# A change to a kernel

A Trainium2 kernel in raw Bass. Each change is traced through the code before it is run; then its result is given, and at the end why.

## The inputs

From the reference program:

~~~python
D_MODEL = 1024
BATCH = 1
SEQ = 1024
DEPTH = 2
GRID_W = 64
CTX_LEN = 256
HEAD_DIM = 64
ATT_WIDTH = D_MODEL // 2
ATT_HEADS = ATT_WIDTH // HEAD_DIM
LRU_WIDTH = D_MODEL // 2
LRU_BLOCKS = 8
LRU_BLOCK = LRU_WIDTH // LRU_BLOCKS
LRU_CONV = 4
LRU_PAD = (2, 1)
LRU_C = 8.0
IN_WIDTH_EVEN = 3 * ATT_WIDTH + 2 * LRU_WIDTH
WIN_ROWS_MAX = 8
WIN_COLS = 16
Q_ROWS = 2
SC_WIDTH = D_MODEL
SC_CONV = 3
SC_PAD = (1, 1)
FFN_HIDDEN = ((8 * D_MODEL + 3 * 256 - 1) // (3 * 256)) * 256
N_EVEN = (DEPTH + 1) // 2
N_ODD = DEPTH // 2
EPS = 1e-6
kernel_name = "hybrid_na_rglru_shortconv_dit"
_drawn_inputs = setup_inputs
def setup_inputs(seed: int = 0) -> dict:
    key = jax.random.key(seed)
    ks = iter(jax.random.split(key, 32))
    D = D_MODEL
    f32 = jnp.float32
    def nrm(shape, s):
        return s * jax.random.normal(next(ks), shape, f32)
    u = jax.random.uniform(next(ks), (N_EVEN, 2, LRU_WIDTH), f32, minval=0.9, maxval=0.999)
    p = u ** (1.0 / LRU_C)
    lam = jnp.log(p) - jnp.log1p(-p)
    return {
        "x": nrm((BATCH, SEQ, D), 1.0),
        "c": nrm((BATCH, D), 1.0),
        "ctx": nrm((BATCH, CTX_LEN, D), 1.0),
        "c_ctx": nrm((D,), 1.0),
        "mod_w": nrm((DEPTH, D, 6 * D), D ** -0.5),
        "mod_b": nrm((DEPTH, 6 * D), 0.02),
        "norm1_g": 1.0 + nrm((DEPTH, D), 0.05),
        "norm2_g": 1.0 + nrm((DEPTH, D), 0.05),
        "ffn_w_gu": nrm((DEPTH, D, 2 * FFN_HIDDEN), D ** -0.5),
        "ffn_w_down": nrm((DEPTH, FFN_HIDDEN, D), FFN_HIDDEN ** -0.5),
        "e_w_in": nrm((N_EVEN, D, IN_WIDTH_EVEN), D ** -0.5),
        "e_w_out": nrm((N_EVEN, ATT_WIDTH + LRU_WIDTH, D), (ATT_WIDTH + LRU_WIDTH) ** -0.5),
        "e_conv_w": nrm((N_EVEN, LRU_CONV, LRU_WIDTH), LRU_CONV ** -0.5),
        "e_conv_b": nrm((N_EVEN, LRU_WIDTH), 0.02),
        "e_lru_wr": nrm((N_EVEN, 2, LRU_BLOCKS, LRU_BLOCK, LRU_BLOCK), LRU_BLOCK ** -0.5),
        "e_lru_br": nrm((N_EVEN, 2, LRU_WIDTH), 0.02),
        "e_lru_wi": nrm((N_EVEN, 2, LRU_BLOCKS, LRU_BLOCK, LRU_BLOCK), LRU_BLOCK ** -0.5),
        "e_lru_bi": nrm((N_EVEN, 2, LRU_WIDTH), 0.02),
        "e_lru_lam": lam,
        "e_rpb": nrm((N_EVEN, ATT_HEADS, 2 * WIN_ROWS_MAX - 1, 2 * WIN_COLS - 1), 0.1),
        "o_w_in": nrm((N_ODD, D, 3 * SC_WIDTH), D ** -0.5),
        "o_conv_w": nrm((N_ODD, SC_CONV, SC_WIDTH), SC_CONV ** -0.5),
        "o_w_out": nrm((N_ODD, SC_WIDTH, D), SC_WIDTH ** -0.5),
        "final_g": 1.0 + nrm((D,), 0.05),
    }
def setup_inputs(seed=0):
    import zlib
    import numpy as np
    out = dict(_drawn_inputs(seed))
    spreads = {}
    factors = {'norm2_g': 2.744, 'e_lru_br': 8.0, 'e_lru_bi': 8.0, 'e_rpb': 8.0}
    for name, (base, spread) in spreads.items():
        noise = np.random.default_rng([zlib.crc32(name.encode()), seed]).standard_normal(out[name].shape)
        drawn = base * np.exp(spread * noise) if base else spread * noise
        out[name] = jnp.asarray(drawn.astype(out[name].dtype))
    for name, factor in factors.items():
        out[name] = (out[name] * factor).astype(out[name].dtype)
    return out
~~~

## The kernel

This version passes the check below. Parts that the changes do not touch are left out, as marked.

~~~python
from contextlib import ExitStack
import concourse.bass as bass
from concourse import mybir
ALU = mybir.AluOpType
ACT = mybir.ActivationFunctionType
AX_X = mybir.AxisListType.X
F32 = mybir.dt.float32
F32R = mybir.dt.float32r
P = 128
EPS = 1e-6
FAR = 1e30
GRID = 64
HALF = 512
UNIT = 1024
class Steps:
    def __init__(self, eng, sem):
        self.eng, self.sem, self.n, self.base = eng, sem, 0, 0
    def run(self, ins):
        ins.then_inc(self.sem, 1)
        self.n += 1
        self.eng.wait_ge(self.sem, self.base + self.n)
    def begin_loop(self, i, per):
        self.start, self.base, self.per = self.n, i * per, per
    def end_loop(self, rounds):
        assert self.n - self.start == self.per, (self.n - self.start, self.per)
        self.n, self.base = self.start + rounds * self.per, 0
def backbone(nc, t):
    x, context, out = t["x"], t["ctx"], t["out"]
    _, SEQ, D = x.shape
    CTX = context.shape[1]
    FT = D // P
    TT = SEQ // P
    CT = CTX // P
    KEYS = CTX + SEQ
    LT = t["e_conv_b"].shape[1] // P
    HID = t["ffn_w_down"].shape[1]
    ROUNDS = HID // (2 * P)
    _, HEADS, NR, NC = t["e_rpb"].shape
    MODS = 6
# ... lines 40 to 42 left out
    with es:
        def sem(name):
            return es.enter_context(nc.semaphore(name))
        def keep(name, shape, dt=F32):
            return es.enter_context(nc.sbuf_tensor(name, shape, dt))
        def at(kb, name, shape, dt=F32):
            with ExitStack() as s:
                if kb:
                    s.enter_context(nc.sbuf_tensor("below_" + name, [P, int(kb * 256)], F32))
                return s.enter_context(nc.sbuf_tensor(name, shape, dt))
        h_spill = nc.dram_tensor("h_spill", (P, FT, SEQ), F32, kind="Internal").ap()
        q_spill = nc.dram_tensor("q_spill", (LT, P, SEQ), F32, kind="Internal").ap()
        k_spill = nc.dram_tensor("k_spill", (LT, P, KEYS), F32, kind="Internal").ap()
        v_spill = nc.dram_tensor("v_spill", (P, TT + CT, LT * P), F32, kind="Internal").ap()
        r_spill = nc.dram_tensor("r_spill", (LT, P, SEQ), F32, kind="Internal").ap()
        PAD = 64
        RPB = HEADS * NR * NC
        rpb_pad = nc.dram_tensor("rpb_pad", (1, PAD + RPB + PAD), F32, kind="Internal").ap()
        rpb_wide = nc.dram_tensor("rpb_wide", (HEADS, NR, GRID, GRID), F32, kind="Internal").ap()
# ... lines 62 to 86 left out
        cond = keep("cond", [P, FT, 2])
        gains = keep("gains", [P, 5, FT])
        half_b = keep("half_b", [P, 16])
        sp2 = keep("sp2", [P, 8])
        sp4 = keep("sp4", [P, 8])
        sp_t = keep("sp_t", [P, 5, 8])
        eps_t = keep("eps_t", [P, 1])
        zero = keep("zero", [P, 1])
        std = keep("std", [P, 2, 4])
        fin_scale = keep("fin_scale", [P, TT])
        h = at(0, "h", [P, FT, SEQ])
        w_hi2 = at(32, "w_hi2", [P, 2, UNIT], F32R)
        w_lo2 = at(40, "w_lo2", [P, 2, UNIT], F32R)
        sq = at(48, "sq", [P, 2, HALF])
        sumsq = at(52, "sumsq", [P, HALF])
        diag = at(54, "diag", [P, 4, P])
        scaled = at(56, "scaled", [P, 2, HALF])
        normed = at(60, "normed", [P, 2, HALF])
        x_in = at(32, "x_in", [P, TT + CT, D])
        ctx_t = at(72, "ctx_t", [P, FT, CTX])
        par_rows = at(80, "par_rows", [124, P])
        b_rows = at(80.5, "b_rows", [96, P])
        zero_row = at(81, "zero_row", [1, PAD])
        hid_hi = at(64, "hid_hi", [P, 2, SEQ], F32R)
        hid_lo = at(72, "hid_lo", [P, 2, SEQ], F32R)
        silu_g = at(80, "silu_g", [P, 2, HALF])
        hid_f = at(84, "hid_f", [P, 2, HALF])
        mod_in_f = at(88, "mod_in_f", [P, 2, UNIT])
        mod_acc_f = at(60, "mod_acc_f", [P, UNIT])
        z_hi = at(64, "z_hi", [P, 2, SEQ], F32R)
        z_lo = at(72, "z_lo", [P, 2, SEQ], F32R)
        cg_sb = at(80, "cg_sb", [P, 2, HALF])
        conv_t = at(84, "conv_t", [P, SEQ])
# ... lines 120 to 136 left out
        EDGE = 14 * GRID
        MID = 10 * GRID
        WIDE = MID + CTX
# ... lines 140 to 151 left out
        bank = es.enter_context(nc.psum_tensor("bank", [P, 8, HALF], F32))
        bank_f = bank[:, :, :].rearrange("p b n -> p (b n)")
        def w_slot(s):
            return (w_hi4[:, s, :], w_lo4[:, s, :]) if s < 4 else (w_hi2[:, s - 4, :], w_lo2[:, s - 4, :])
        U_P = 0
        U_V = U_P + 4 * LT
        U_O = U_V + 4
        U_F0 = U_O + 2 * FT
        U_S = U_F0 + 6 * ROUNDS
        U_F1 = U_S + 4 * FT
        U_END = U_F1 + 6 * ROUNDS
# ... lines 163 to 170 left out
        s_const = sem("constants_ready")
# ... lines 172 to 174 left out
        s_bc, s_scal, s_nhi, s_norm = sem("rstd_spread"), sem("scaled_ready"), sem("normed_hi"), sem("norm_done")
# ... lines 176 to 208 left out
        def alone(eng):
            eng.sem_inc(s_alone, 1)
        NORMS = ([(h, 0, HALF, 0, mods, SH1), (h, 1, HALF, 0, mods, SH1), (ctx_t, 0, CTX, 1, mods_ctx, SH1)]
# ... lines 212 to 215 left out
        N_X, N_CTX, N_F0, N_S, N_F1, N_END = 0, 2, 3, 5, 7, 9
        def cols(n):
            a, half, w, *_ = NORMS[n]
            return slice(half * HALF, half * HALF + w)
        SPREAD = (6, 5, 7) + (6,) * 8
        PAR = dict(n1=0, n2=16, nf=32, conv_w=40, conv_b=56, br=60, bi=68, lam=76, short_w=84, c=108)
        def window(b):
            lo = [min(max(r - 4, 0), SEQ // GRID - 8) for r in (2 * b, 2 * b + 1)]
            return lo[0] * GRID, lo[0] != lo[1]
        V_TILES = TT + CT
        V_ORDER = list(range(TT, V_TILES)) + list(range(TT))
        STEPS = TT * HEADS
        BLOCKS = STEPS // 4
        LABELS = 6
        def slots(b):
            first, count = window(b)[0] // P, 4 + window(b)[1]
            labels = [c if b < 4 else TT - 1 - c for c in range(first, first + count)]
            return {0 if n == LABELS - 1 else n: r for r, n in enumerate(labels)}
        def spans(half):
            out_ = []
            for n in (1, 2, 3, 0, 4, 5):
                c = n if half == 0 else TT - 1 - n
                at_ = [i for i in range(4) for f, wide in (window(4 * half + i),) if f // P <= c < f // P + 4 + wide]
                out_.append((0 if n == LABELS - 1 else n, c, at_[0], at_[-1] + 1))
            return out_[:3] + [(5 + x, TT + x, 0, 4) for x in range(CT)] + out_[3:]
        def block_of(g):
            hd, half = divmod(g, 2)
            return slice(64 * (hd % 2), 64 * (hd % 2) + 64), hd // 2, slice(half * HALF, (half + 1) * HALF)
        def width(s):
            return MID if window(s % TT)[1] else HALF
        GROUPS = ((0, 0), (1, 0), (0, 1), (1, 1), (0, 2), (2, 0), (2, 1), (2, 2), (3, 0), (3, 1))
        def used_p(i, j):
            return s_proj, 10 * i + (5, 4, 8, 10)[j]
        def used_o(j):
            return s_out, j + 1
        def used_f(layer, i, j):
            if j < 4:
                return s_gu, 8 * ROUNDS * layer + 8 * i + 5 + j
            return s_out, OUT_F[layer] + 16 * i + 16
        def used_s(i, j):
            return (s_sg, 12 * i + (3, 4, 6, 9, 10, 12)[j]) if j < 6 else (s_out, OUT_S + 16 * i + 16)
        OUT_F = (2 * FT, 2 * FT + 16 * (ROUNDS + FT // 2))
        OUT_S = 2 * FT + 16 * ROUNDS
        block = es.enter_context(nc.Block())
        @block.sync
        def _(sp):
            w_in, w_out = t["e_w_in"][0], t["e_w_out"][0]
            AW = LT * P
            def load_unit(u, parity, src):
                if not isinstance(u, int) or u >= 2:
                    sp.wait_ge(s_split, u - 1)
                    if not isinstance(u, int):
                        alone(sp)
                dst = raw[:, parity, :]
                if len(src.shape) == 3:
                    dst = dst.rearrange("p (k m) -> p k m", k=src.shape[1])
                sp.dma_start(dst, src).then_inc(s_raw[parity], 16)
            def column_unit(w, col):
                return w[:, bass.ds(col, P)].rearrange("(k p) m -> p k m", p=P)
            r = 0
            for src in (t["norm1_g"].rearrange("l (r c) -> (l r) c", c=P),
# ... lines 277 to 285 left out
                        t["c_ctx"].rearrange("(r c) -> r c", c=P)):
                sp.dma_start(par_rows[r:r + src.shape[0], :], src).then_inc(s_par, 16)
                r += src.shape[0]
            assert r == 124
# ... lines 290 to 300 left out
            for c in range(2):
                for k in range(FT):
                    sp.wait_ge(s_modmm, c * FT + k + 1)
                    sp.dma_start(mod_ring[:, k % 4, :], mod_w[0, c, k]).then_inc(s_mod[k % 4], 16)
            def load_mod(ring, layer, which, n, k):
                sp.wait_ge(s_macc, 8 * n + (k + 1))
                if not isinstance(n, int):
                    alone(sp)
                sp.dma_start(ring[:, k % 2, :], mod_w[layer, bass.ds(which, 1), k].rearrange("a p n -> p (a n)")).then_inc(s_mu[k % 2], 16)
            for head in range(HEADS):
                src = bass.AP(tensor=rpb_pad.tensor, offset=PAD + head * NR * NC + NC // 2, ap=[[NC, NR], [-1, GRID], [1, GRID]])
                if head == 0:
                    sp.wait_ge(s_rpb, 48)
                sp.dma_start(rpb_wide[head], src).then_inc(s_wide, 16)
            def load_gates(i):
                for d in range(2):
                    for g, w in enumerate((t["e_lru_wr"], t["e_lru_wi"])):
                        for a in range(2):
                            sp.dma_start(gate_w[64 * a:64 * a + 64, 2 * d + g, 64 * a:64 * a + 64],
                                         w[0, d, bass.ds(2 * i + a, 1)].rearrange("a p n -> p (a n)")).then_inc(s_gw, 16)
            def load_mod_p(n, k):
                load_mod(mod_in_p, 0, n + 2, n, k)
# ... lines 323 to 337 left out
            def load_bias(head):
                for a in range(2):
                    sp.dma_start(bias_t[64 * a:64 * a + 64, head % 2, 0:EDGE].rearrange("p (j c) -> p j c", c=GRID),
                                 rpb_wide[head, 1 - a:15 - a].rearrange("j c k -> c j k")).then_inc(s_braw, 16)
            def load_head(head):
                pair, hh = divmod(head, 2)
                k_to, q_to = (k_raw0, q_raw0) if head < 2 else (k_raw, q_raw)
                for a in range(2):
                    half = slice(64 * a, 64 * a + 64)
                    sp.dma_start(k_to[half, :], k_spill[pair, 64 * hh:64 * hh + 64, :]).then_inc(s_hraw, 16)
                    sp.dma_start(q_to[half, :], q_spill[pair, 64 * hh:64 * hh + 64, :]).then_inc(s_hraw, 16)
            def load_values(pair):
                sp.dma_start(v_raw[:], v_spill[:, :, pair * P:(pair + 1) * P]).then_inc(s_vraw, 16)
# ... lines 351 to 383 left out
            def ffn_loads(layer, u0, i, mod=None):
                gu, down = t["ffn_w_gu"][layer], t["ffn_w_down"][layer]
                for j, off in enumerate((0, HID, P, HID + P)):
                    load_unit(6 * i + (u0 + j), j % 2, column_unit(gu, i * (2 * P) + off))
                    if mod is not None:
                        for k in (2 * j, 2 * j + 1):
                            load_mod(mod_in_f, 1, mod, mod + LT, k)
                for j in range(2):
                    load_unit(6 * i + (u0 + 4 + j), j % 2, down[bass.ds(i * (2 * P) + j * P, P), :])
# ... lines 393 to 411 left out
        def _(pool):
# ... lines 413 to 422 left out
            def split(u, slot, parity, free=None):
                w_hi, w_lo = w_slot(slot)
                pool.wait_ge(s_raw[parity], 8 * u + (16 - 8 * parity))
                if free is not None:
                    pool.wait_ge(*free)
                nc.gpsimd.tensor_tensor(w_hi, raw[:, parity, :], ones[:, 0:1].to_broadcast([P, UNIT]),
                                        ALU.mult).then_inc(s_hi, 1)
                pool.wait_ge(s_hi, u + 1)
                nc.gpsimd.tensor_tensor(w_lo, raw[:, parity, :], w_hi, ALU.subtract).then_inc(s_split, 1)
            def store_lru(i):
                pool.wait_ge(s_lru, i + 2)
                nc.gpsimd.dma_start(r_spill[i], lru_q[:, 0, 0:SEQ]).then_inc(s_rst, 16)
                pool.wait_ge(s_rst, 16 * (i + 1))
                pool.sem_inc(s_rfree, 1)
            for j in range(4):
                split(j, j, j % 2)
            pool.wait_ge(s_spill, 16)
            pool.wait_ge(s_norm, 8 * (N_CTX + 1))
            nc.gpsimd.memset(gate_w[:], 0.0).then_inc(s_gwz, 1)
            for lo, w in ((0, 2), (CTX + 2, 3), (KEYS + 5, 1)):
# ... lines 443 to 453 left out
            def build_bias(head):
# ... lines 455 to 469 left out
                pool.wait_ge(s_bias, head + 1)
            def high(dst, src, n):
                return nc.gpsimd.tensor_tensor(dst, src, ones[:, 0:1].to_broadcast([P, n]), ALU.mult)
            def split_head(head):
# ... lines 474 to 480 left out
                pool.wait_ge(s_hstep, 3 * head + 2)
                nc.gpsimd.tensor_tensor(k_lo[:, slot, :], k_from[:], k_hi[:, slot, :], ALU.subtract).then_inc(s_hstep, 1)
                pool.wait_ge(s_hstep, 3 * head + 3)
                nc.gpsimd.tensor_tensor(q_st[64:P, slot, :], q_from[64:P, :], q_st[64:P, slot, :], ALU.subtract).then_inc(s_hd, 1)
                pool.wait_ge(s_hd, head + 1)
            def split_values(pair):
                slot = pair % 2
                pool.wait_ge(s_vraw, 16 * (pair + 1))
                if pair >= 2:
                    pool.wait_ge(s_pv, 4 * (pair - 1))
                src, hi, lo = (a.rearrange("p t c -> p (t c)") for a in (v_raw[:, :, :], v_hi[:, slot], v_lo[:, slot]))
                steps.run(high(hi, src, KEYS))
                nc.gpsimd.tensor_tensor(lo, src, hi, ALU.subtract).then_inc(s_vp, 1)
            split_head(0)
            build_bias(0)
# ... lines 496 to 498 left out
            def split_lru(j):
                high(act_hi[:, LT + j, :], r_f[:, j, :], SEQ).then_inc(s_ylh, 1)
                pool.wait_ge(s_ylh, j + 1)
                nc.gpsimd.tensor_tensor(act_lo[:, LT + j, :], r_f[:, j, :], act_hi[:, LT + j, :], ALU.subtract).then_inc(s_yll, 1)
            for head in range(2, HEADS):
                if head % 2 == 0:
# ... lines 505 to 529 left out
        def _(pe):
            def product(dst, w, x_hi, x_lo, first, last):
                w_hi, w_lo = w
                pe.matmul(dst, w_hi, x_hi, start=first, stop=False)
                pe.matmul(dst, w_lo, x_hi, start=False, stop=False)
                return pe.matmul(dst, w_hi, x_lo, start=False, stop=last)
            def columns(dst, slot, a_hi, a_lo, sl, norm=None):
                w_hi, w_lo = w_slot(slot)
                for k in range(FT):
                    if norm is not None:
                        pe.wait_ge(s_norm, 8 * norm + k + 1)
                    w = (w_hi[:, k * P:(k + 1) * P], w_lo[:, k * P:(k + 1) * P])
                    mm = product(dst, w, a_hi[:, k, sl], a_lo[:, k, sl], k == 0, k == FT - 1)
                return mm
            def norm_sum(n):
                pe.wait_ge(s_sum, 8 * (n + 1))
                for j in range(NORMS[n][2] // P):
                    mm = pe.matmul(bank[:, 7, j:j + 1], sumsq[:, j * P:(j + 1) * P], ones[:, 0:1], start=True, stop=True)
                mm.then_inc(s_ss, 1)
            def norm_spread(n):
                pe.wait_ge(s_rstd, n + 1)
                for j in range(NORMS[n][2] // P):
                    mm = pe.matmul(bank[:, SPREAD[n], j * P:(j + 1) * P], ones[:, :], diag[:, j, :], start=True, stop=True)
                mm.then_inc(s_bc, 1)
            def mod_totals(n, acc):
                pe.wait_ge(s_macc, 8 * n + 10)
                for m in range(FT):
                    mm = pe.matmul(bank[:, 7, m:m + 1], acc[:, m * P:(m + 1) * P], ones[:, 0:1], start=True, stop=True)
                mm.then_inc(s_mfin, 1)
# ... lines 559 to 612 left out
            def project_in(i):
                for g, (unit, part) in enumerate(GROUPS):
                    if part == 0:
                        pe.wait_ge(s_split, 4 * i + unit + 1)
                    pe.wait_ge(s_projev, 10 * i + g + 1)
                    if part == 2:
                        mm = columns(bank[:, g % 5, 0:CTX], unit, ctx_hi, ctx_lo, slice(0, CTX), N_CTX)
                    else:
                        mm = columns(bank[:, g % 5, :], unit, act_hi, act_lo, slice(part * HALF, (part + 1) * HALF), part)
                    mm.then_inc(s_proj, 1)
            def gates(i):
                pe.wait_ge(s_conv, i + 2)
                pe.wait_ge(s_gw, i * 128 + 128)
                for g in range(12):
                    lo = (g % 3) * HALF
                    w = min(HALF, KEYS - lo)
                    pe.wait_ge(s_gatev, 12 * i + g + 1)
                    pe.matmul(bank[:, 5 + g % 3, 0:w], gate_w[:, g // 3, :], x_conv[:, lo:lo + w],
                              start=True, stop=True).then_inc(s_gate, 1)
# ... lines 632 to 686 left out
            def inverse_spread(g):
                pe.wait_ge(s_inv, g + 1)
                if g:
                    pe.wait_ge(s_invr, g)
                for j in range(4):
                    mm = pe.matmul(bank[:, 7, j * P:(j + 1) * P], inv[:, 4 * g + j:4 * g + j + 1].to_broadcast([P, P]), ident[:],
                                   start=True, stop=True)
                mm.then_inc(s_spread, 1)
# ... lines 695 to 718 left out
            def project_out(half, m, dst):
                slot = (half * FT + m) % 4
                pe.wait_ge(s_split, U_O + half * FT + m + 1)
                w_hi, w_lo = w_slot(slot)
                sl = slice(half * HALF, (half + 1) * HALF)
                for n in range(FT):
                    k = (n + LT) % FT
                    if half * FT + m == 0 and k == 0:
                        pe.wait_ge(s_yl, BLOCKS)
                    w = (w_hi[:, k * P:(k + 1) * P], w_lo[:, k * P:(k + 1) * P])
                    mm = product(dst, w, act_hi[:, k, sl], act_lo[:, k, sl], n == 0, n == FT - 1)
                return mm
# ... lines 731 to 743 left out
                def down(half, m, dst):
                    if m == 0:
                        pe.wait_ge(s_split, 6 * i + (u0 + 6))
                        pe.wait_ge(s_hid, 4 * i + (q0 + 2 * half + 2))
                    sl = slice(half * HALF, (half + 1) * HALF)
                    for k in range(2):
                        w_hi, w_lo = w_slot(4 + k)
                        w = (w_hi[:, m * P:(m + 1) * P], w_lo[:, m * P:(m + 1) * P])
                        mm = product(dst, w, hid_hi[:, k, sl], hid_lo[:, k, sl], k == 0, k == 1)
                    return mm
# ... lines 754 to 776 left out
                def down(half, m, dst):
                    if m == 0:
                        pe.wait_ge(s_split, 8 * i + (U_S + 8))
                        pe.wait_ge(s_z, 4 * i + half + 3)
                    sl = slice(half * HALF, (half + 1) * HALF)
                    for k in range(2):
                        w_hi, w_lo = w_slot(2 + k)
                        w = (w_hi[:, m * P:(m + 1) * P], w_lo[:, m * P:(m + 1) * P])
                        mm = product(dst, w, z_hi[:, k, sl], z_lo[:, k, sl], k == 0, k == 1)
                    return mm
# ... lines 787 to 816 left out
        def _(act):
            def square(n, f, ready=None):
                src, half, w, *_ = NORMS[n]
                if ready is not None:
                    act.wait_ge(*ready)
                if 8 * n + f >= 2:
                    act.wait_ge(s_sum, 8 * n + f - 1)
                nc.scalar.activation(sq[:, f % 2, 0:w], src[:, f, cols(n)], ACT.Square).then_inc(s_sq, 1)
            def rms(n):
                act.wait_ge(s_ss, n + 1)
                nc.scalar.activation(std[:, 0, 0:NORMS[n][2] // P], bank[:, 7, 0:NORMS[n][2] // P], ACT.Sqrt,
                                     bias=eps_t[:, 0:1], scale=1.0 / D).then_inc(s_sqrt, 1)
            def modulate(n, f):
                _, half, w, gain, shift, which = NORMS[n]
                act.wait_ge(s_scal, 8 * n + f + 1)
                if 8 * n + f >= 2:
                    act.wait_ge(s_norm, 8 * n + f - 1)
                g, b = gains[:, gain, f:f + 1], shift[:, which, f:f + 1]
                nc.scalar.activation(normed[:, f % 2, 0:w], scaled[:, f % 2, 0:w], ACT.Identity, bias=b, scale=g)
                dst = (ctx_hi if n == N_CTX else act_hi)[:, f, cols(n)]
                nc.scalar.activation(dst, scaled[:, f % 2, 0:w], ACT.Identity, bias=b, scale=g).then_inc(s_nhi, 1)
            def norm_pair(n, n0):
                for f in range(FT):
                    square(n, f, (s_hup, n0 + f + 3))
                rms(n)
                for f in range(2):
                    square(n + 1, f, (s_hup, n0 + FT + f + 3))
                for f in range(FT):
                    if n != N_END:
                        modulate(n, f)
                    if f + 2 < FT:
                        square(n + 1, f + 2, (s_hup, n0 + FT + f + 5))
                rms(n + 1)
                if n != N_END:
                    for f in range(FT):
                        modulate(n + 1, f)
# ... lines 853 to 855 left out
            for tt in range(TT + CT):
                src = x[0, tt * P:(tt + 1) * P, :] if tt < TT else context[0, (tt - TT) * P:(tt - TT + 1) * P, :]
                if tt == 2:
                    act.wait_ge(s_par, 16 * 12)
                act.dma_start(x_in[:, tt, :], src).then_inc(s_x[tt], 16)
            act.wait_ge(s_param, 1)
            for j in range(2):
# ... lines 863 to 868 left out
            act.wait_ge(s_xpd, TT + CT)
            act.wait_ge(s_const, 1)
            nc.scalar.activation(sp_t[:, 1, :], sp_t[:, 0, :], ACT.Exp, scale=-1.0).then_inc(s_act, 1)
            act.wait_ge(s_rpb, 48)
            for n in (0, 1, 2):
# ... lines 874 to 880 left out
            act.dma_start(h_spill, h[:, :, :]).then_inc(s_spill, 16)
            act.wait_ge(s_const, 2)
            for n in (0, 1, 2):
                for f in range(FT):
                    modulate(n, f)
            act.wait_ge(s_spill, 16)
            act.wait_ge(s_norm, 8 * (N_CTX + 1))
            act.wait_ge(s_const, 3)
            with act.Fori(0, LT) as i:
                def out_of(g):
                    act.wait_ge(s_proj, 10 * i + g + 1)
                act.wait_ge(s_conv, i + 1)
                for g, (unit, part) in enumerate(GROUPS[:8]):
# ... lines 894 to 902 left out
                    nc.scalar.activation(qk_out[:, o, 0:w], bank[:, g % 5, 0:w], ACT.Copy,
                                         scale=-(64 ** -0.5) if unit == 1 else 1.0).then_inc(s_projev, 1)
                    act.wait_ge(s_projev, 10 * i + (5 + g + 1))
                    alone(act)
# ... lines 907 to 914 left out
                for g in range(12):
# ... lines 916 to 919 left out
                    nc.scalar.activation((lru_i if m % 2 else lru_r)[:, m // 2, lo:lo + w], bank[:, 5 + g % 3, 0:w], ACT.Tanh,
                                         bias=half_b[:, bass.ds(i + (m % 2 * 8 + m // 2 * LT), 1)], scale=0.5).then_inc(s_gatev, 1)
                act.wait_ge(s_gatev, 12 * i + 15)
                act.wait_ge(s_rfree, i + 1)
                alone(act)
                for d in range(2):
                    sp = sp2[:, bass.ds(i + d * LT, 1)]
                    nc.scalar.activation(lru_q[:, d, :], lru_r[:, d, :], ACT.Tanh, bias=sp, scale=sp).then_inc(s_s, 1)
                for d in range(2):
                    sp = sp4[:, bass.ds(i + d * LT, 1)]
                    nc.scalar.activation(lru_r[:, d, :], lru_r[:, d, :], ACT.Exp, bias=sp, scale=sp).then_inc(s_s, 1)
                act.wait_ge(s_s, 4 * i + 4)
                alone(act)
# ... lines 933 to 940 left out
            def exps(s):
                w = width(s) + CTX
                act.wait_ge(s_min, s + 1)
                nc.scalar.activation(probs[s % 3][:, 0:w], probs[s % 3][:, 0:w], ACT.Exp, bias=low_all[:, s:s + 1], scale=-1.0,
                                     accum_out=sums[:, s:s + 1]).then_inc(s_exp, 1)
            def turned_high(s):
                g, i = divmod(s, 4)
                pt, lo = pt_hi[g % 2][:, i], 4 if window(s % TT)[1] else 5
                if s == 4:
                    act.wait_ge(s_vst, 16 * (TT + CT))
                if i == 0 and g >= 2:
                    act.wait_ge(s_pv, g - 1)
                act.wait_ge(s_pt, 2 * s + 1)
                nc.scalar.copy(pt[:, 0:4, :], bank[:, 4, :].rearrange("p (c n) -> p c n", n=P)).then_inc(s_pth, 1)
                act.wait_ge(s_pt, 2 * s + 2)
                nc.scalar.copy(pt[:, lo:7, :], bank[:, 5, (lo - 4) * P:3 * P].rearrange("p (c n) -> p c n", n=P)).then_inc(s_pth, 1)
            def inverse_rows(g):
                rows = block_of(g)[0]
                act.wait_ge(s_spread, g + 1)
                if g:
                    act.wait_ge(s_yf, g)
                nc.scalar.copy(inv_rows[rows, :], bank[rows, 7, :]).then_inc(s_invr, 1)
            def y_high(g):
                act.wait_ge(s_yf, g + 1)
                nc.scalar.copy(act_hi[block_of(g)], y_f[block_of(g)]).then_inc(s_yh, 1)
            for j in range(-1, STEPS + 6):
# ... lines 967 to 972 left out
                if j >= 9 and j % 4 == 1:
                    y_high((j - 9) // 4)
            act.wait_ge(s_const, 4)
            norm_pair(N_F0, 0)
            def ffn_round(layer, i):
                q0 = 4 * ROUNDS * layer
                for q in range(4):
                    half, tile = divmod(q, 2)
                    act.wait_ge(s_gu, 8 * i + (2 * q0 + 2 * q + 1))
                    act.wait_ge(s_hidf, 4 * i + (q0 + q + 1))
                    nc.scalar.activation(silu_g[:, q % 2, :], bank[:, 2 * tile, :], ACT.Silu).then_inc(s_silu, 1)
                    act.wait_ge(s_hidf, 4 * i + (q0 + q + 3))
                    nc.scalar.copy(hid_hi[:, tile, half * HALF:(half + 1) * HALF], hid_f[:, q % 2, :]).then_inc(s_hidh, 1)
            with act.Fori(0, ROUNDS - 1) as i:
                ffn_round(0, i)
            ffn_round(0, ROUNDS - 1)
            act.wait_ge(s_const, 5)
            norm_pair(N_S, OUT_F[0] + 16 * (ROUNDS - 1))
            def short_round(i):
                for tile in range(2):
                    n = 4 * i + 2 * tile
                    for half in range(2):
                        act.wait_ge(s_sg, 12 * i + (6 * tile + 2 * half + 1))
                        nc.scalar.copy(cg_sb[:, half, :], bank[:, 2 * half, :]).then_inc(s_cg, 1)
                    for half in range(2):
                        act.wait_ge(s_zf, n + half + 3)
                        nc.scalar.copy(z_hi[:, tile, half * HALF:(half + 1) * HALF], z_f[:, half, :]).then_inc(s_zh, 1)
# ... lines 1000 to 1007 left out
            for tt in range(TT):
# ... lines 1009 to 1012 left out
                nc.scalar.activation(fin_rows[:, tt % 2, 0:HALF], bank[:, 2 * (tt % 2), :], ACT.Copy,
                                     scale=fin_scale[:, tt:tt + 1]).then_inc(s_fra, 1)
        @block.vector
        def _(dve):
            steps = Steps(dve, s_dve)
            V = nc.vector
            def add_squares(n, f):
                w = NORMS[n][2]
                dve.wait_ge(s_sq, 8 * n + f + 1)
                if f == 0:
                    if n:
                        dve.wait_ge(s_ss, n)
                    V.tensor_copy(sumsq[:, 0:w], sq[:, 0, 0:w]).then_inc(s_sum, 1)
                else:
                    dve.wait_ge(s_sum, 8 * n + f)
                    V.tensor_tensor(sumsq[:, 0:w], sumsq[:, 0:w], sq[:, f % 2, 0:w], ALU.add).then_inc(s_sum, 1)
            def inverse_rms(n):
                dve.wait_ge(s_sqrt, n + 1)
                if 0 < n < N_END:
                    dve.wait_ge(s_bc, n)
                w = NORMS[n][2] // P
                if n >= N_END:
                    V.reciprocal(fin_scale[:, w * (n - N_END):w * (n - N_END + 1)], std[:, 0, 0:w]).then_inc(s_fscale, 1)
                    return
                steps.run(V.reciprocal(std[:, 1, 0:w], std[:, 0, 0:w]))
                for j in range(w):
                    last = V.tensor_scalar(diag[:, j, :], ident[:], std[:, 1, j:j + 1], None, ALU.mult)
                last.then_inc(s_rstd, 1)
            def scale(n, f):
                src, half, w, gain, *_ = NORMS[n]
                dve.wait_ge(s_bc, n + 1)
                if 8 * n + f >= 2:
                    dve.wait_ge(s_nhi, 8 * n + f - 1)
                V.tensor_tensor(scaled[:, f % 2, 0:w], src[:, f, cols(n)], bank[:, SPREAD[n], 0:w], ALU.mult).then_inc(s_scal, 1)
            def low(n, f):
                w = NORMS[n][2]
                dve.wait_ge(s_nhi, 8 * n + f + 1)
                a_hi, a_lo = (ctx_hi, ctx_lo) if n == N_CTX else (act_hi, act_lo)
                V.tensor_tensor(a_lo[:, f, cols(n)], normed[:, f % 2, 0:w], a_hi[:, f, cols(n)], ALU.subtract).then_inc(s_norm, 1)
            def apply_norm(n, between=lambda f: None):
                scale(n, 0)
                scale(n, 1)
                for f in range(FT):
                    low(n, f)
                    if f + 2 < FT:
                        scale(n, f + 2)
                    between(f)
            def update(n0, idx, gate):
                half, m = divmod(idx, FT)
                dve.wait_ge(s_out, n0 + idx + 1)
                dst = h[:, m, half * HALF:(half + 1) * HALF]
                V.scalar_tensor_tensor(out=dst, in0=bank[:, 4 + m % 2, :], scalar=mods[:, gate, m:m + 1], in1=dst,
                                       op0=ALU.mult, op1=ALU.add).then_inc(s_hup, 1)
            def mod_unit(n, k, ring, acc):
                dve.wait_ge(s_mu[k % 2], 64 * n + 16 * (k // 2 + 1))
                if k == 0:
                    dve.wait_ge(s_mfin, n + 1)
                    ins = V.tensor_scalar(acc[:], ring[:, 0, :], cond[:, 0, 0:1], None, ALU.mult)
                else:
                    dve.wait_ge(s_macc, 8 * n + (k + 2))
                    ins = V.scalar_tensor_tensor(out=acc[:], in0=ring[:, k % 2, :], scalar=cond[:, k, 0:1], in1=acc[:],
                                                 op0=ALU.mult, op1=ALU.add)
                ins.then_inc(s_macc, 1)
            def mod_set(n, row):
                dve.wait_ge(s_mfin, n + 2)
                V.tensor_tensor(mods[:, bass.ds(row, 1), :].rearrange("p a f -> p (a f)"), bank[:, 7, 0:FT],
                                mod_bias[:, bass.ds(row, 1), :].rearrange("p a f -> p (a f)"), ALU.add).then_inc(s_mset, 1)
            def set_gains(*sets):
                for k, src, which, g in sets:
                    last = V.scalar_tensor_tensor(out=gains[:, k, :], in0=src[:, which, :], scalar=1.0, in1=par[:, g:g + FT],
                                                  op0=ALU.add, op1=ALU.mult)
                last.then_inc(s_const, 1)
            def last_updates(n0, gate, n):
                for f in range(FT):
# ... lines 1087 to 1098 left out
                def between(f):
                    if f + 3 < FT:
                        update(n0, FT + f + 3, gate)
                    if f + 2 < FT:
                        add_squares(n + 1, f + 2)
# ... lines 1104 to 1122 left out
            lam = par[:, PAR["lam"]:PAR["lam"] + 8]
            steps.run(V.tensor_scalar(sp_t[:, 2, :], lam, -1.0, None, ALU.mult))
            V.tensor_tensor(sp_t[:, 0, :], sp_t[:, 2, :], lam, ALU.max).then_inc(s_const, 1)
            steps.run(V.tensor_scalar(half_b[:], par[:, PAR["br"]:PAR["br"] + 16], 0.5, None, ALU.mult))
            for n in (0, 1, 2):
                for f in range(FT):
                    add_squares(n, f)
                inverse_rms(n)
            for c in range(2):
                dve.wait_ge(s_modt, c + 1)
                summed = bank[:, 4, 2 * c * FT:2 * (c + 1) * FT].rearrange("p (m j) -> p m j", j=2)
                for j, dst in enumerate((mods, mods_ctx)):
                    V.tensor_tensor(dst[:, c, :], summed[:, :, j], mod_bias[:, c, :], ALU.add).then_inc(s_modset, 1)
            dve.wait_ge(s_modset, 2 * 2)
            set_gains((0, mods, SC1, PAR["n1"]), (1, mods_ctx, SC1, PAR["n1"]))
            for n in (0, 1, 2):
                apply_norm(n)
            dve.wait_ge(s_act, 1)
            e, y, y2, acc = (sp_t[:, k, :] for k in (1, 3, 4, 0))
            steps.run(V.tensor_scalar(y2, e, 2.0, None, ALU.add))
            steps.run(V.reciprocal(y, y2))
            steps.run(V.tensor_tensor(y, e, y, ALU.mult))
            steps.run(V.tensor_tensor(y2, y, y, ALU.mult))
            steps.run(V.tensor_scalar(acc, y2, 1.0 / 17, 1.0 / 15, ALU.mult, ALU.add))
            for k in (13, 11, 9, 7, 5, 3, 1):
                steps.run(V.tensor_tensor(acc, acc, y2, ALU.mult))
                steps.run(V.tensor_scalar(acc, acc, 1.0 / k, None, ALU.add))
            steps.run(V.tensor_tensor(acc, acc, y, ALU.mult))
            steps.run(V.tensor_scalar(sp_t[:, 2, :], sp_t[:, 2, :], 0.0, 2.0, ALU.max, ALU.mult))
            steps.run(V.scalar_tensor_tensor(out=sp2[:], in0=acc, scalar=4.0, in1=sp_t[:, 2, :], op0=ALU.mult, op1=ALU.add))
            V.tensor_scalar(sp4[:], sp2[:], -2.0, None, ALU.mult).then_inc(s_const, 1)
            def convolve(i):
                dve.wait_ge(s_projev, 10 * i + 10)
                for j in range(4):
                    w = par[:, bass.ds(i + (PAR["conv_w"] + j * LT), 1)]
                    for part, (src, dst, n) in enumerate(((0, 0, CTX), (CTX + 3, CTX, SEQ))):
                        win, xc = x_pad[:, src + j:src + j + n], x_conv[:, dst:dst + n]
                        if j == 0:
                            ins = V.tensor_scalar(xc, win, w, par[:, bass.ds(i + PAR["conv_b"], 1)], ALU.mult, ALU.add)
                        else:
                            ins = V.scalar_tensor_tensor(out=xc, in0=win, scalar=w, in1=xc, op0=ALU.mult, op1=ALU.add)
                        if part:
                            ins.then_inc(s_conv, 1) if j == 3 else steps.run(ins)
            def recur(i):
                for k in range(2):
                    mod_unit(i, k, mod_in_p, mod_acc_p)
                for d in range(2):
                    R, I, Q = lru_r[:, d, :], lru_i[:, d, :], lru_q[:, d, :]
# ... lines 1171 to 1178 left out
                    else:
                        rev, lat = slice(CTX - 1, None, -1), slice(KEYS - 1, CTX - 1, -1)
                        steps.run(V.tensor_tensor_scan(Q[:, rev], R[:, rev], I[:, rev], 0.0, ALU.mult, ALU.add))
                        steps.run(V.tensor_tensor_scan(Q[:, lat], R[:, lat], I[:, lat], Q[:, 0:1], ALU.mult, ALU.add))
                    for k in range(3 * d + 2, 3 * d + 5):
                        mod_unit(i, k, mod_in_p, mod_acc_p)
                steps.run(V.tensor_tensor(lru_i[:, 0, 0:SEQ], lru_q[:, 0, CTX:], lru_q[:, 1, CTX:], ALU.add))
                dve.wait_ge(s_projev, 10 * i + 15)
                V.scalar_tensor_tensor(out=lru_q[:, 0, 0:SEQ], in0=lru_i[:, 0, 0:SEQ], scalar=0.5, in1=g_gelu[:],
                                       op0=ALU.mult, op1=ALU.mult).then_inc(s_lru, 1)
            dve.wait_ge(s_pad, 3)
            convolve(0)
            recur(0)
            with dve.Fori(1, LT) as i:
                steps.begin_loop(i - 1, 11)
                convolve(i)
                mod_set(i - 1, i + 1)
                recur(i)
            steps.end_loop(LT - 1)
            mod_set(LT - 1, LT + 1)
            dve.wait_ge(s_mset, LT)
            set_gains((2, mods, SC2, PAR["n2"]))
            dve.wait_ge(s_v, V_TILES)
            def logits(s):
                hd, b = divmod(s, TT)
                k0, wide = window(b)
                w = width(s)
                o = 2 * (s % 2) * HALF
                at0 = EDGE if wide else (k0 - 2 * b * GRID) + 6 * GRID
                if s >= 3:
                    dve.wait_ge(s_pt, 2 * (s - 3) + 2)
                if b == 0:
                    dve.wait_ge(s_bias, hd + 1)
                dve.wait_ge(s_sc, s + 1)
                steps.run(V.tensor_tensor_reduce(out=probs[s % 3][:, w:w + CTX], in0=bank_f[:, o + w:o + w + CTX],
                                                 in1=zero[:, 0:1].to_broadcast([P, CTX]), scale=1.0, scalar=FAR, op0=ALU.add,
                                                 op1=ALU.min, accum_out=low_ctx[:, s:s + 1]))
                V.tensor_tensor_reduce(out=probs[s % 3][:, 0:w], in0=bank_f[:, o:o + w], in1=bias_t[:, hd % 2, at0:at0 + w],
                                       scale=1.0, scalar=low_ctx[:, s:s + 1], op0=ALU.add, op1=ALU.min,
                                       accum_out=low_all[:, s:s + 1]).then_inc(s_min, 1)
            def inverse_sums(g):
                dve.wait_ge(s_exp, 4 * g + 4)
                V.reciprocal(inv[:, 4 * g:4 * g + 4], sums[:, 4 * g:4 * g + 4]).then_inc(s_inv, 1)
            def turned_low(s):
                g, i = divmod(s, 4)
                lo = 4 if window(s % TT)[1] else 5
                for n, (part, src) in enumerate(((slice(0, 4), bank[:, 4, :]), (slice(lo, 7), bank[:, 5, (lo - 4) * P:3 * P]))):
                    dve.wait_ge(s_pth, 2 * s + n + 1)
                    V.tensor_tensor(pt_lo[g % 2][:, i, part, :], src.rearrange("p (c n) -> p c n", n=P),
                                    pt_hi[g % 2][:, i, part, :], ALU.subtract).then_inc(s_ptl, 1)
            def y_scaled(g):
                rows, pair, sl = block_of(g)
                dve.wait_ge(s_pv, g + 1)
                dve.wait_ge(s_invr, g + 1)
                V.tensor_tensor(y_f[rows, pair, sl], bank[rows, 6, :], inv_rows[rows, :], ALU.mult).then_inc(s_yf, 1)
            def y_low(g):
                dve.wait_ge(s_yh, g + 1)
                V.tensor_tensor(act_lo[block_of(g)], y_f[block_of(g)], act_hi[block_of(g)], ALU.subtract).then_inc(s_yl, 1)
            for j in range(-2, STEPS + 7):
                if j + 2 < STEPS:
# ... lines 1239 to 1248 left out
            def hidden(layer, i, mod=None):
                q0 = 4 * ROUNDS * layer
                for q in range(4):
# ... lines 1252 to 1256 left out
                    sl = slice(half * HALF, (half + 1) * HALF)
                    V.tensor_tensor(hid_lo[:, tile, sl], hid_f[:, q % 2, :], hid_hi[:, tile, sl], ALU.subtract).then_inc(s_hid, 1)
                    if mod is not None:
                        for k in ((0, 1), (2, 3), (4,), ())[q]:
                            mod_unit(mod, k, mod_in_f, mod_acc_f)
            def ffn(layer, norm):
                first = 0 if layer else MODS
                with dve.Fori(first, ROUNDS - 1) as i:
                    hidden(layer, i)
                    for idx in range(16):
                        update(16 * i + OUT_F[layer], idx, MODS * layer + G2)
                hidden(layer, ROUNDS - 1)
                last_updates(OUT_F[layer] + 16 * (ROUNDS - 1), MODS * layer + G2, norm)
            with dve.Fori(0, MODS) as i:
                hidden(0, i, LT + i)
                for idx in range(16):
                    update(16 * i + OUT_F[0], idx, G2)
                    if idx in (1, 4, 7):
                        mod_unit(i + LT, 5 + idx // 3, mod_in_f, mod_acc_f)
                    if idx == 13:
                        mod_set(i + LT, i + MODS)
            dve.wait_ge(s_mset, LT + MODS)
            set_gains((3, mods, MODS + SC1, PAR["n1"] + FT), (4, mods, MODS + SC2, PAR["n2"] + FT))
            ffn(0, N_S)
            for lo in (0, SEQ + 1):
                V.memset(t_pad[:, lo:lo + 1], 0.0).then_inc(s_tz, 1)
            dve.wait_ge(s_tz, 2)
            def short(i):
                for tile in range(2):
                    n, g = 4 * i + 2 * tile, 12 * i + 6 * tile
                    for half in range(2):
                        dve.wait_ge(s_cg, n + half + 1)
                        dve.wait_ge(s_sg, g + (2 * half + 2))
                        V.tensor_tensor(t_pad[:, 1 + half * HALF:1 + (half + 1) * HALF], cg_sb[:, half, :],
                                        bank[:, 2 * half + 1, :], ALU.mult).then_inc(s_t, 1)
                    dve.wait_ge(s_t, n + 2)
                    for j in range(3):
                        w = par[:, bass.ds(2 * i + (PAR["short_w"] + j * FT + tile), 1)]
                        if j == 0:
                            steps.run(V.tensor_scalar(conv_t[:], t_pad[:, 0:SEQ], w, None, ALU.mult))
                        else:
                            steps.run(V.scalar_tensor_tensor(out=conv_t[:], in0=t_pad[:, j:j + SEQ], scalar=w, in1=conv_t[:],
                                                             op0=ALU.mult, op1=ALU.add))
                    for half in range(2):
                        sl = slice(half * HALF, (half + 1) * HALF)
                        dve.wait_ge(s_sg, g + (5 + half))
                        V.tensor_tensor(z_f[:, half, :], conv_t[:, sl], bank[:, half, :], ALU.mult).then_inc(s_zf, 1)
                        dve.wait_ge(s_zh, n + half + 1)
                        V.tensor_tensor(z_lo[:, tile, sl], z_f[:, half, :], z_hi[:, tile, sl], ALU.subtract).then_inc(s_z, 1)
            with dve.Fori(0, FT // 2 - 1) as i:
                steps.begin_loop(i, 6)
# ... lines 1308 to 1312 left out
            last_updates(OUT_S + 16 * (FT // 2 - 1), MODS + G1, N_F1)
            dve.wait_ge(s_norm, 8 * N_END)
            for f in range(FT):
                last = V.tensor_scalar(gain_diag[:, f, :], ident[:], par[:, PAR["nf"] + f:PAR["nf"] + f + 1], None, ALU.mult)
# ... lines 1317 to 1325 left out
INPUTS = ("x", "c", "ctx", "c_ctx", "mod_w", "mod_b", "norm1_g", "norm2_g", "ffn_w_gu", "ffn_w_down", "e_w_in",
          "e_w_out", "e_conv_w", "e_conv_b", "e_lru_wr", "e_lru_br", "e_lru_wi", "e_lru_bi", "e_lru_lam", "e_rpb",
          "o_w_in", "o_conv_w", "o_w_out", "final_g")
def kernel(**inputs):
# ... lines 1330 to 1334 left out
    for name in INPUTS:
        a = np.ascontiguousarray(inputs[name])
        arrays["in_" + name] = a
        tensors[name] = nc.dram_tensor("in_" + name, a.shape, F32, kind="ExternalInput").ap()
    tensors["out"] = nc.dram_tensor("out", inputs["x"].shape, F32, kind="ExternalOutput").ap()
# ... lines 1340 to 1343 left out
~~~

## The check

Each version is built for the chip and then run in the instruction-level simulator with its race detector on. The run must end, and the outputs must be finite and agree with the reference within bounds. A version can fail by a data race, a semaphore race, a deadlock, NaN or inf, wrong values, a read of memory that it has not written, or a refusal by the build. The simulator fills memory that was never written with NaN and refuses most reads of bytes that still belong to an earlier tile. The race detector takes semaphore waits and drains, with what follows from them, as order. Queue order serves between TensorE's matmuls and transposes, except in the row-tile case below; on another engine it does not order a compute instruction's write after an earlier compute instruction's read, whatever the distance. It also counts as data races, when nothing orders them, two engines on one PSUM bank and 32-partition quadrant, reads included; two matmuls from different row tiles of one tiling mode into one bank and quadrant; and two Pool instructions in which different Q7 cores both read or both write the same 16 partitions, the cores being counted from each operand's start partition. A wait on an engine's compute instruction covers its earlier compute instructions. Most reads of SBUF or PSUM bytes last written under another tensor's name are refused, padding included.

## Change 1, to the kernel above

~~~diff
--- before.py
+++ after.py
@@ -101,7 +101,6 @@
         sumsq = at(52, "sumsq", [P, HALF])
         diag = at(54, "diag", [P, 4, P])
         scaled = at(56, "scaled", [P, 2, HALF])
-        normed = at(60, "normed", [P, 2, HALF])
         x_in = at(32, "x_in", [P, TT + CT, D])
         ctx_t = at(72, "ctx_t", [P, FT, CTX])
         par_rows = at(80, "par_rows", [124, P])
@@ -829,12 +828,8 @@
             def modulate(n, f):
                 _, half, w, gain, shift, which = NORMS[n]
                 act.wait_ge(s_scal, 8 * n + f + 1)
-                if 8 * n + f >= 2:
-                    act.wait_ge(s_norm, 8 * n + f - 1)
-                g, b = gains[:, gain, f:f + 1], shift[:, which, f:f + 1]
-                nc.scalar.activation(normed[:, f % 2, 0:w], scaled[:, f % 2, 0:w], ACT.Identity, bias=b, scale=g)
                 dst = (ctx_hi if n == N_CTX else act_hi)[:, f, cols(n)]
-                nc.scalar.activation(dst, scaled[:, f % 2, 0:w], ACT.Identity, bias=b, scale=g).then_inc(s_nhi, 1)
+                nc.scalar.activation(dst, scaled[:, f % 2, 0:w], ACT.Identity, bias=shift[:, which, f:f + 1]).then_inc(s_nhi, 1)
             def norm_pair(n, n0):
                 for f in range(FT):
                     square(n, f, (s_hup, n0 + f + 3))
@@ -1043,12 +1038,14 @@
                 dve.wait_ge(s_bc, n + 1)
                 if 8 * n + f >= 2:
                     dve.wait_ge(s_nhi, 8 * n + f - 1)
-                V.tensor_tensor(scaled[:, f % 2, 0:w], src[:, f, cols(n)], bank[:, SPREAD[n], 0:w], ALU.mult).then_inc(s_scal, 1)
+                V.scalar_tensor_tensor(out=scaled[:, f % 2, 0:w], in0=src[:, f, cols(n)], scalar=gains[:, gain, f:f + 1],
+                                       in1=bank[:, SPREAD[n], 0:w], op0=ALU.mult, op1=ALU.mult).then_inc(s_scal, 1)
             def low(n, f):
-                w = NORMS[n][2]
+                _, _, w, _, shift, which = NORMS[n]
                 dve.wait_ge(s_nhi, 8 * n + f + 1)
                 a_hi, a_lo = (ctx_hi, ctx_lo) if n == N_CTX else (act_hi, act_lo)
-                V.tensor_tensor(a_lo[:, f, cols(n)], normed[:, f % 2, 0:w], a_hi[:, f, cols(n)], ALU.subtract).then_inc(s_norm, 1)
+                V.scalar_tensor_tensor(out=a_lo[:, f, cols(n)], in0=scaled[:, f % 2, 0:w], scalar=shift[:, which, f:f + 1],
+                                       in1=a_hi[:, f, cols(n)], op0=ALU.add, op1=ALU.subtract).then_inc(s_norm, 1)
             def apply_norm(n, between=lambda f: None):
                 scale(n, 0)
                 scale(n, 1)
~~~

### Trace

1. The hunks, in order.
- The allocations lose `normed` (at 60 KiB, `[P, 2, HALF]`, 4 KiB).
- `modulate(n, f)` on ScalarE loses the wait on `s_norm` at `8 * n + f - 1`, the activation into `normed` and the gain scale. The activation into `act_hi`/`ctx_hi` keeps only `bias=shift[...]` and still increments `s_nhi`.
- `scale(n, f)` on VectorE becomes a `scalar_tensor_tensor` with `gains[:, gain, f:f + 1]` as its scalar, still writing `scaled[:, f % 2, 0:w]` and incrementing `s_scal`.
- `low(n, f)` on VectorE now reads `scaled[:, f % 2, 0:w]` and `shift[:, which, f:f + 1]` in place of `normed`, writes `a_lo`, and increments `s_norm`.

2. Does dropping `normed` move anything? `at` enters the tensor in a local `ExitStack` that closes on return, and each offset is explicit. `scaled` runs from 56 to 60 KiB (2 x 512 x 4 = 4096 bytes) and stays there. `mod_acc_f` at 60 stays as well. The printed uses of `normed` were only in `modulate` and `low`, and both are gone.

3. Is the arithmetic unchanged? Before, the value was `(src * rstd) * g + b`. Now `scale` gives `(src * g) * rstd`, the activation adds `b` with its default scale, and `low` forms `(scaled + b) - hi` with `op0=ALU.add, op1=ALU.subtract`. The order of the subtraction is right: in0 plus scalar, minus in1. Only rounding differs, so the split into high and low holds.

4. Are the operands legal? `scale` has in0 in SBUF and in1 in `bank[:, SPREAD[n], 0:w]`, hence one PSUM tensor, with a pointer scalar in SBUF. `low` has two SBUF tensors, both starting at partition 0, and an SBUF scalar at partition 0, so the quadrants match. Two VectorE operands of this form already appear in `update`. Nothing is refused here.

5. The new read of `gains` on VectorE: who writes it, and what orders it? In the first pass VectorE issues `dve.wait_ge(s_modset, 2 * 2)`, then `set_gains((0, mods, ...), (1, mods_ctx, ...))`, whose last instruction does `last.then_inc(s_const, 1)` and brings `s_const` to 2. The next issue is `apply_norm(0)`, which starts with `scale(0, 0)`.
- Its waits: `dve.wait_ge(s_bc, n + 1)`, with n = 0 the value 1. The `s_nhi` wait needs `8 * n + f >= 2`, so it is absent for f = 0 and f = 1.
- `s_bc` reaches 1 from `norm_spread(0)`, which waits `s_rstd` at 1. That comes from `inverse_rms(0)`, issued before `set_gains`. It says nothing of the writes to `gains`.
- Before the change the reader of `gains` was ScalarE, behind `act.wait_ge(s_const, 2)`. VectorE has no such wait.
So `scale(0, 0)` reads `gains[:, 0, 0:1]`, written two VectorE instructions earlier, with no semaphore between. The Trainium skill's VectorE page states that the pipeline drain does not make a same-engine read after write safe, and that a per-partition scalar operand is read stale with no wait between two consecutive instructions. Here one instruction intervenes, which that page says removed staleness on silicon; still, no wait or drain orders the pair.

6. The new read of `scaled` in `low`: what keeps the slot until it ends? In `apply_norm`, VectorE issues scale 0, scale 1, low 0, scale 2, low 1, scale 3, up to low 5, scale 7, low 6, low 7.
- First trip: `low(0, 0)` waits `s_nhi` at 1 and reads `scaled[:, 0, :]`. The next instruction `scale(0, 2)` writes `scaled[:, 0, :]`. Its waits are `s_bc` at 1 and `s_nhi` at `8*0 + 2 - 1 = 1`.
- `s_nhi` at 1 is the increment of `modulate(0, 0)`, which waited only `s_scal` at 1, that is `scale(0, 0)`. That precedes `low(0, 0)`.
So no chain leads from the completion of `low(0, 0)` to `scale(0, 2)`.

7. Could another wait cover it? Only `s_norm` is raised by `low`. The old `modulate` waited on it, so the `s_nhi` count used to imply earlier lows; that wait is deleted. For the middle trip f = 4, `low(0, 4)` reads slot 0 and `scale(0, 6)` waits `s_nhi` at 5, raised by `modulate(0, 4)` behind `s_scal` at 5. The scale with that count was issued before `low(0, 4)`. The same gap stands. For the last trip, `low(0, 5)` and `scale(0, 7)` share slot 1 in the same way, with `s_nhi` at 6.

8. Does VectorE queue order close it? The check takes queue order as no order for a write after an earlier read on an engine other than TensorE. The write in `scale(n, f + 2)` follows the read in `low(n, f)` with nothing but the queue. The pair is unordered on every schedule, six times per norm. Across norms it also appears: `low(0, 6)` reads slot 0 and `scale(1, 0)` writes it behind `s_bc` at 2 and `s_nhi` at 7, neither of which follows from that low.

9. The ScalarE side: does `modulate` still have its waits? It reads `scaled` after `s_scal` at `8n + f + 1`, and `scale(n, f + 2)` waits for its `s_nhi`. That closes its own read. Two readers share the slot now, and only the ScalarE one is guarded.

10. `shift` in `low`: `mods` and `mods_ctx` are written by VectorE with `s_modset` increments and `dve.wait_ge(s_modset, 2 * 2)` follows, so the first three norms have these ordered. For the FFN norms the shift rows come through `mod_set`, with `dve.wait_ge(s_mset, ...)` ahead of the later `set_gains` calls. These close.

11. Deadlock: one wait was removed and none was added, with every increment count unchanged (`s_scal`, `s_nhi` and `s_norm` one each per f). No cycle arises.

12. Weighing: the arithmetic and layout hold, and progress is assured. Two unordered pairs remain on VectorE: the `gains` write against the read in `scale(0, 0)`, and the read of `scaled` in `low` against the write in `scale(n, f + 2)`. The second is certain by the queue rule on every schedule, and both lie in the first pass, before any output. The forecast is a data race report, with values that would likely be right otherwise.

Verdict before the run: it fails with a data race (chance of passing: 4 in 100).

### Result

The version failed with a data race.

~~~text
RaceCondition: Single-core race (core 0)
READ(gains) without proper synchronization with prior op WRITE(gains) which is DVE instruction #57, but this READ is only synchronized with DVE instructions through #56.
Prior Instruction I-11146 : DVE TensorScalarPtr wait:S[mod_set]>=4 out=[dt.float32@gains_set:[[40, 128], [1, 8]]] in=[dt.float32@mods_set+8:[[96, 128], [1, 8]], 1, dt.float32@par_set:[[124, 128], [1, 8]]] op0=AluOpType.add reverse0=False op1=AluOpType.mult reverse1=False apply_transpose=False is_tensor_scalar_addr=False is_scalar_tensor_tensor=True is_tensor_tensor_scan=False negate_second_output=False 
Current Instruction I-11149 : DVE TensorScalarPtr wait:S[rstd_spread]>=1 out=[dt.float32@scaled_set:[[1024, 128], [1, 512]]] in=[dt.float32@h_set:[[8192, 128], [1, 512]], dt.float32@gains_set:[[40, 128], [1, 1]], dt.float32@bank_set+3072:[[4096, 128], [1, 512]]] op0=AluOpType.mult reverse0=False op1=AluOpType.mult reverse1=False apply_transpose=False is_tensor_scalar_addr=False is_scalar_tensor_tensor=True is_tensor_tensor_scan=False negate_second_output=False  update:S[scaled_ready]++1
~~~

## Trying a fix

Step 5 found it: I-11149, `scale(0, 0)`, reads `gains` written by I-11146, DVE instruction #57, from `set_gains`, but is synchronized only through #56. `s_const` must be awaited after each `set_gains`. Steps 6 to 8 require `scale` to await `s_norm` before reusing `scaled`.

~~~diff
--- before.py
+++ after.py
@@ -1038,5 +1038,5 @@
                 dve.wait_ge(s_bc, n + 1)
                 if 8 * n + f >= 2:
-                    dve.wait_ge(s_nhi, 8 * n + f - 1)
+                    dve.wait_ge(s_norm, 8 * n + f - 1)
                 V.scalar_tensor_tensor(out=scaled[:, f % 2, 0:w], in0=src[:, f, cols(n)], scalar=gains[:, gain, f:f + 1],
                                        in1=bank[:, SPREAD[n], 0:w], op0=ALU.mult, op1=ALU.mult).then_inc(s_scal, 1)
@@ -1133,4 +1133,5 @@
             dve.wait_ge(s_modset, 2 * 2)
             set_gains((0, mods, SC1, PAR["n1"]), (1, mods_ctx, SC1, PAR["n1"]))
+            dve.wait_ge(s_const, 2)
             for n in (0, 1, 2):
                 apply_norm(n)
@@ -1196,4 +1197,5 @@
             dve.wait_ge(s_mset, LT)
             set_gains((2, mods, SC2, PAR["n2"]))
+            dve.wait_ge(s_const, 4)
             dve.wait_ge(s_v, V_TILES)
             def logits(s):
@@ -1275,4 +1277,5 @@
             dve.wait_ge(s_mset, LT + MODS)
             set_gains((3, mods, MODS + SC1, PAR["n1"] + FT), (4, mods, MODS + SC2, PAR["n2"] + FT))
+            dve.wait_ge(s_const, 5)
             ffn(0, N_S)
             for lo in (0, SEQ + 1):
~~~

Counts 2, 4 and 5 of `s_const` are the increments of the three `set_gains` calls. `s_norm` at `8 * n + f - 1` means the low two positions earlier has finished, and that low awaited its `s_nhi`, so both readers of the slot are covered. Each awaited low is issued before the scale, so no deadlock should arise. The remaining risk is a left-out line that raises `s_const` or calls `scale` in another order, which the existing ScalarE waits make unlikely. Chance of passing: 90 in 100.

The patched version passed the check.

The run confirms that the patched waits pass together; it tests no hunk alone, and the patched version was not run on a chip. The wait at 2 and the `s_norm` wait cure the two faults. "`s_const` must be awaited after each `set_gains`" is false: the waits at 4 and 5 add order the `s_bc` chain already gives. Given up is the overlap of each `scale(n, f + 2)` with `low(n, f)`.

## Why change 1 failed

The rule behind the message is that VectorE's queue order alone does not order a read after an earlier write. Before the change ScalarE read `gains`, behind `act.wait_ge(s_const, 2)`. `scale(0, 1)` has the same gap as `scale(0, 0)`. The other `scale` calls of the first three norms also wait `s_nhi`, raised by `modulate` behind ScalarE's wait at 2. From `N_F0` on, the `scale` calls wait `s_bc`, which follows through `s_rstd` and `s_sqrt` from `rms`, behind ScalarE's waits at 4 or 5.

For a chip: the Trainium skill's VectorE page says a same-engine read after write is unsafe, but that one intervening VectorE instruction removed the staleness it measured. The second `set_gains` write intervenes here, so harm is unclear (not run).

The trace in hindsight. Step 5 decided it, and its reading of the waits holds. Step 12 says of the `scaled` pair, "The second is certain by the queue rule on every schedule", which is true, but the `gains` pair is equally certain and was met first. No step checks the `gains` reads of the norms from `N_F0` on, which the chain through `s_bc` already orders. The second fault, `low(n, f)` against `scale(n, f + 2)`, no run shows. The patched version removes it, keeping two slots, with a wait on `s_norm` at `8 * n + f - 1`, which is `low` two back.

To carry over. When a read moves to the engine that writes the buffer, check that this engine itself waits on the writer's semaphore, since a wait on the old reader's engine protects nothing there unless a chain of waits leads from it to the new read, and check that each slot's reuse waits for its new reader.
